# A change to a kernel

A Trainium2 kernel in Tile for eight cores. Each change is traced through the code before it is run; then its result is given, and at the end why.

## The inputs

From the reference program:

~~~python
D_MODEL = 1024
BATCH = 1
SEQ = 512
DEPTH = 1
CHUNK = 64
HEAD_DIM = 64
A_HEADS = 4
IDX_HEADS = 4
IDX_DIM = 64
TOPK_MAX = 256
A_QBLOCK = 64
B_HEADS = 4
B_PREV_CHUNKS = 8
B_REL_PAST = 256
B_REL_FUTURE = CHUNK - 1
B_REL_SIZE = B_REL_PAST + B_REL_FUTURE + 1
C_HEADS = 4
C_KV_HEADS = 2
WINDOW = 128
C_PREV_CHUNKS = WINDOW // CHUNK - 1
D_HEADS = 4
SB_QBLOCK = 128
T5_BUCKETS = 32
T5_MAX_DIST = 128
T5_HEADS = A_HEADS + C_HEADS
N_BRANCH = 4
BRANCH_WIDTH = 4 * HEAD_DIM
D_FF = -(-(8 * D_MODEL) // (3 * 256)) * 256
ALPHA = (2 * DEPTH) ** 0.25
BETA = (8 * DEPTH) ** -0.25
LN_EPS = 1e-5
NEG_INF = -1e30
IN_WIDTH = sum(IN_SIZES)
kernel_name = 'hybrid_chunk_streaming_block'
_drawn_inputs = setup_float32
def setup_float32(seed: int = 0) -> dict:
    key = jax.random.key(0)
    ks = jax.random.split(key, 14)
    def nrm(k, shape, scale):
        return jax.random.normal(k, shape, jnp.float32) * scale
    return {
        'x': nrm(ks[0], (BATCH, SEQ, D_MODEL), 1.0),
        'w_in': nrm(ks[1], (DEPTH, D_MODEL, IN_WIDTH), D_MODEL ** -0.5),
        'rel_bias_b': nrm(ks[2], (DEPTH, B_REL_SIZE, B_HEADS), 0.5),
        'sinks_c': nrm(ks[3], (DEPTH, C_HEADS), 1.0),
        'w_branch': nrm(ks[4], (DEPTH, N_BRANCH, BRANCH_WIDTH, D_MODEL), BETA * BRANCH_WIDTH ** -0.5),
        'w_out': nrm(ks[5], (DEPTH, D_MODEL, D_MODEL), BETA * D_MODEL ** -0.5),
        'ln_mix_g': 1.0 + nrm(ks[6], (DEPTH, D_MODEL), 0.02),
        'ln_mix_b': nrm(ks[7], (DEPTH, D_MODEL), 0.02),
        'w_ffn_in': nrm(ks[8], (DEPTH, D_MODEL, 2 * D_FF), D_MODEL ** -0.5),
        'w_ffn_out': nrm(ks[9], (DEPTH, D_FF, D_MODEL), BETA * D_FF ** -0.5),
        'ln_ffn_g': 1.0 + nrm(ks[10], (DEPTH, D_MODEL), 0.02),
        'ln_ffn_b': nrm(ks[11], (DEPTH, D_MODEL), 0.02),
        't5_table': nrm(ks[12], (T5_BUCKETS, T5_HEADS), 0.5),
    }
def setup_float32(seed=0):
    import zlib
    import numpy as np
    out = dict(_drawn_inputs(seed))
    spreads = {}
    factors = {'rel_bias_b': 5.977,
     'sinks_c': 22.656,
     'ln_mix_b': 2.751,
     'ln_ffn_g': 8.556,
     'ln_ffn_b': 8.278,
     't5_table': 3.354}
    for name, (base, spread) in spreads.items():
        noise = np.random.default_rng([zlib.crc32(name.encode()), seed]).standard_normal(out[name].shape)
        drawn = base * np.exp(spread * noise) if base else spread * noise
        out[name] = jnp.asarray(drawn.astype(out[name].dtype))
    for name, factor in factors.items():
        out[name] = (out[name] * factor).astype(out[name].dtype)
    return out
def setup_inputs():
    return {k: jnp.asarray(v).astype(jnp.bfloat16) for k, v in setup_float32(0).items()}
~~~

## The kernel

This version passes the check below.

~~~python
import math
import numpy as np
import ml_dtypes
from concourse import mybir
import concourse.bass as bass
from concourse.masks import make_identity
from concourse.kernels.custom_comms.mesh import (
    tile_mesh_allgather_device,
    tile_mesh_alltoall_device,
)
BF = mybir.dt.bfloat16
F = mybir.dt.float32
AF = mybir.ActivationFunctionType
OP = mybir.AluOpType
AX = mybir.AxisListType
ET = mybir.EngineType
G = [list(range(8))]
ALPHA = 2 ** 0.25
EPS = 1e-5
NEG = -1e30
ALLC = ("core_a", "core_b", "hbm")
def input_shard_spec():
    return {
        "x": (None, ALLC, None),
        "w_ffn_out": (None, ALLC, None),
    }
def _bucket(rel):
    n = np.abs(rel)
    large = 8 + (np.log(np.maximum(n, 1).astype(np.float32) / np.float32(8))
                 / np.float32(math.log(16.0)) * np.float32(8)).astype(np.int32)
    large = np.minimum(large, 15)
    return np.where(rel > 0, 16, 0) + np.where(n < 8, n, large)
def _tables():
    u = np.arange(1024)
    sel5 = np.zeros((32, 1024), np.float32)
    sel5[_bucket(np.clip(u - 511, -511, 511)), u] = 1
    k = np.arange(512)
    adm = np.zeros((8, 512), np.float32)
    cm = np.zeros((8, 128), np.float32)
    md = np.zeros((8, 128, 4, 64), np.float32)
    p = np.arange(128)
    for c in range(8):
        adm[c] = np.where(k < 64 * (c + 1), 0.0, NEG)
        for kt in range(4):
            md[c, :, kt, :] = np.where((kt * 128 + p)[:, None] < 64 * c + np.arange(64)[None, :], 0.0, NEG)
    cm[0, :64] = NEG
    sq = np.zeros((8, 128, 4, 64), np.float32)
    for c in range(8):
        for t in range(64):
            sq[c, 64 * (c % 2) + t, c // 2, t] = 0.125
    cst = np.zeros((5, 128, 128), np.float32)
    q = p % 64
    same = (q[:, None] == q[None, :])
    lo, hi = p < 64, p >= 64
    cst[0] = -1.0 * (p[:, None] >= p[None, :])
    cst[1] = same * lo[:, None] * NEG
    cst[2] = same * hi[:, None] * NEG
    cst[3] = same
    cst[4] = same & ~(lo[:, None] & hi[None, :])
    b = lambda a: np.ascontiguousarray(a.astype(ml_dtypes.bfloat16))
    return dict(sel5=b(sel5), adm=b(adm), cm=b(cm), md=b(md.reshape(8, 128, 256)), sq=b(sq.reshape(8, 128, 256)), cst=b(cst.transpose(1, 0, 2)))
def kernel(tc, ins, outs):
    nc = tc.nc
    x, w_in, wbr, wout = ins["x"], ins["w_in"], ins["w_branch"], ins["w_out"]
    wfi, wfo = ins["w_ffn_in"], ins["w_ffn_out"]
    out = outs[0]
    T = {n: nc.inline_tensor(a, name="tb_" + n) for n, a in _tables().items()}
    spid = nc.sync.partition_id()
    gpid = nc.gpsimd.partition_id()
    dma = nc.sync.dma_start
    mm, act, V_, P_, S_ = nc.tensor.matmul, nc.scalar.activation, nc.vector, nc.gpsimd, nc.scalar
    with tc.sbuf_pool(name="sb", bufs=1) as sb, tc.psum_pool(name="ps", bufs=8) as pp, \
            tc.tile_pool(name="dr", bufs=1, space=bass.MemoryType.DRAM) as dr, \
            tc.manual_schedule(engines={ET.PE, ET.Activation, ET.DVE, ET.Pool, ET.SP}):
        share = dict(og0="al0", og1="al1", x1_0="xT0", x1_1="xT1", zp="wg", sg0="rel", t2="th0", t1="th1")
        def st(shape, dt, name):
            return sb.tile(shape, dt, name=name, tag=share.get(name, name))
        def pt(shape, name, dt=F):
            return pp.tile(shape, dt, name=name, tag="ps")
        def wcols(t, c0, n):
            return t[0, :, bass.ds(c0, n)].rearrange("(k p) c -> p k c", p=128)
        def dep(a, b):
            tc.add_manual_dep(a.ins if hasattr(a, "ins") else a, (b.ins if hasattr(b, "ins") else b).name,
                              mybir.DependencyInfo(mybir.DependencyClass.Sync, mybir.DependencyReason.DATA), reason="dma order")
        class Exchange:
            def __init__(self, stream, shared):
                self.cm = tc.collective(replica_groups=G, shared_outs=shared, sems=len(shared), stream=stream)
                self.cc, self.i, self.n = self.cm.__enter__(), 0, len(shared)
            def send(self, o, i, rearrange=None):
                sem = self.cc.sems[self.i]
                pat = dict(rearrange=rearrange) if rearrange else dict(repeat="R p f -> S p R f")
                inc = self.cc.remote_dma_broadcast_einops(o, i, remote_sem=sem, **pat)
                self.cc.wait_inc(sem, inc, acquire=[o])
                self.i += 1
                if self.i == self.n:
                    self.cm.__exit__(None, None, None)
        wz = st([128, 512], BF, "wz")
        V_.memset(wz[:], 0.0)
        xc = st([128, 512], BF, "xc")
        for h in range(2):
            dma(out=xc[64 * h:64 * h + 64, :], in_=x[0, :, 512 * h:512 * h + 512])
        adma = nc.scalar.dma_start
        apid = nc.scalar.partition_id()
        wik = st([128, 8, 68], BF, "wik")
        dma(out=wik[:], in_=w_in[0, :, 1024:1092].rearrange("(k p) c -> p k c", p=128))
        wiq = st([128, 8, 256], BF, "wiq")
        dma(out=wiq[:], in_=w_in[0, :, 768:1024].rearrange("(k p) c -> p k c", p=128))
        lnr = st([128, 4, 512], BF, "lnr")
        V_.memset(lnr[:], 0.0)
        sel2 = st([128, 128], BF, "sel2")
        V_.memset(sel2[:], 0.0)
        V_.memset(sel2[0:1, 0:64], 1.0)
        V_.memset(sel2[32:33, 64:128], 1.0)
        adm2 = st([128, 256], BF, "adm2")
        for j in range(2):
            adma(out=adm2[64 * j:64 * j + 64, :],
                in_=T["adm"][bass.ds(apid, 1), 256 * j:256 * j + 256].broadcast_to([64, 256]))
        nc.scalar.preload_act_table_set("exp_and_others")
        sel5 = st([32, 1024], BF, "sel5")
        adma(out=sel5[:], in_=T["sel5"][:, :])
        t5 = st([32, 8], BF, "t5")
        adma(out=t5[:], in_=ins["t5_table"][:, :])
        rb = st([64, 5, 4], BF, "rb")
        adma(out=rb[:], in_=ins["rel_bias_b"][0, :, :].rearrange("(k p) c -> p k c", p=64))
        off4 = spid * 128 + 256 + 836 * ((spid + 6) // 8) + 512 * (spid // 4) + 256 * ((spid + 2) // 8)
        w4 = st([128, 8, 256], BF, "w4")
        def load_w4(hf):
            for g in range(2):
                i_ = dma(out=w4[:, 4 * hf:4 * hf + 4, 128 * g:128 * g + 128],
                         in_=w_in[0, 512 * hf:512 * hf + 512, bass.ds(off4 + 256 * g, 128)].rearrange("(k p) c -> p k c", p=128))
                if hf == 0 and g == 0:
                    dep(i_, i_ikc)
        xT = [st([128, 8, 4, 64], BF, f"xT{h}") for h in range(2)]
        xTf = [t[:].rearrange("p r k t -> p r (k t)") for t in xT]
        ikT = st([128, 8, 64], BF, "ikT")
        ident = st([128, 128], BF, "ident")
        make_identity(nc, ident[:])
        ex1 = Exchange("e1", [xTf[0], ikT[:], xTf[1]])
        iqz = st([128, 4, 64], BF, "iqz")
        P_.memset(iqz[:], 0.0)
        flip = st([128, 128], BF, "flip")
        P_.memset(flip[:], 0.0)
        P_.affine_select(out=flip[0:64, 0:64], in_=flip[0:64, 0:64], compare_op=OP.not_equal, fill=1.0, base=-63,
                         pattern=[[1, 64]], channel_multiplier=1)
        def warm(n, nm):
            p = pt([128, 512], "pwarm" + nm)
            for i in range(n):
                mm(p[:], lhsT=wz[:, 0:128], rhs=wz[:], start=True, stop=True)
        warm(4, "0")
        xcT = st([128, 8, 64], BF, "xcT")
        p = pt([128, 4, 2, 64], "pxT", BF)
        for k in range(4):
            nc.tensor.transpose(p[:, k, :, :].rearrange("p h t -> p (h t)"), xc[:, 128 * k:128 * k + 128], ident[:])
        V_.tensor_copy(xcT[:].rearrange("p (h k) t -> p k h t", h=2), p[:])
        V_.tensor_copy(flip[64:128, 64:128], flip[0:64, 0:64])
        ex1.send(xTf[0], xcT[:, 0:4, :].rearrange("p k t -> p (k t)"))
        pik = pt([128, 64], "pik")
        for k in range(8):
            for j in range(2):
                mm(pik[64 * j:64 * j + 64, :], lhsT=wik[:, k, 0:64], rhs=xcT[:, k, :], start=(k == 0), stop=(k == 7))
        ikc = st([128, 64], BF, "ikc")
        i_ikc = V_.tensor_copy(ikc[:], pik[:])
        ex1.send(ikT[:], ikc[:])
        ex1.send(xTf[1], xcT[:, 4:8, :].rearrange("p k t -> p (k t)"))
        al = [st([128, 8, 512], BF, f"al{m}") for m in range(2)]
        qr = st([96, 8, 64], BF, "qr")
        gT = st([128, 4, 8, 64], BF, "gT")
        gTx = gT[:].rearrange("p i (h m) t -> p (i h) m t", h=2)
        ex2 = Exchange("e2", [al[0][:], al[1][:], qr[:], gTx])
        admz = st([128, 512], BF, "admz")
        cmz = st([128, 128], BF, "cmz")
        ones = st([128, 128], BF, "ones")
        nones = st([128, 128], BF, "nones")
        ones1k = st([128, 128], BF, "ones1k")
        epst = st([128, 2], F, "epst")
        qz = {b: st([128, 2, 128], BF, "qz" + b) for b in "ABCD"}
        P_.memset(admz[:], 0.0)
        P_.memset(cmz[:], 0.0)
        P_.memset(nones[:], -1.0)
        P_.memset(ones[:], 1.0)
        P_.memset(ones1k[:], 1.0 / 1024)
        P_.memset(epst[:, 0:1], 0.0)
        P_.memset(epst[:, 1:2], EPS)
        for b in "DBCA":
            P_.memset(qz[b][:], 0.0)
        d1 = st([128, 128], BF, "d1")
        d2 = st([128, 128], BF, "d2")
        a_hi = float(np.float32(ml_dtypes.bfloat16(ALPHA)))
        a_lo = float(np.float32(ml_dtypes.bfloat16(ALPHA - a_hi)))
        P_.tensor_scalar(out=d1[:], in0=ident[:], scalar1=a_hi, scalar2=None, op0=OP.mult)
        P_.tensor_scalar(out=d2[:], in0=ident[:], scalar1=a_lo, scalar2=None, op0=OP.mult)
        warm(3, "00")
        piq = pt([128, 2, 64], "piq")
        for m in range(2):
            for k in range(8):
                mm(piq[:, m, :], lhsT=wiq[:, k, 128 * m:128 * m + 128], rhs=xcT[:, k, :], start=(k == 0), stop=(k == 7))
        for h2 in range(2):
            V_.tensor_copy(iqz[64 * h2:64 * h2 + 64, h2::2, :], piq[64 * h2:64 * h2 + 64, :, :])
        piw = pt([128, 4], "piw")
        for j in range(2):
            for k in range(8):
                mm(piw[64 * j:64 * j + 64, :], lhsT=xcT[:, k, :], rhs=wik[:, k, 64:68], start=(k == 0), stop=(k == 7))
        iw = st([128, 4], F, "iw")
        V_.tensor_copy(iw[:], piw[:])
        rel = st([128, 4, 256], F, "rel")
        S = st([128, 256], F, "S")
        for h in range(4):
            ps = pt([128, 256], f"psc{h}")
            for j in range(2):
                mm(ps[64 * j:64 * j + 64, :], lhsT=iqz[:, h, :], rhs=ikT[:, 4 * j:4 * j + 4, :], start=True, stop=True)
            act(out=rel[:, h, :], in_=ps[:], func=AF.Relu)
        for h in range(4):
            V_.scalar_tensor_tensor(out=S[:], in0=rel[:, h, :], scalar=iw[:, h:h + 1],
                                    in1=(adm2[:] if h == 0 else S[:]), op0=OP.mult, op1=OP.add)
        L = st([128, 128], F, "L")
        W = st([128, 256], F, "W")
        def topk(lo, hi):
            for it in range(lo, hi):
                V_.max(out=L[:, 8 * it:8 * it + 8], in_=(S if it == 0 else W)[:])
                if it < 15:
                    V_.match_replace(out=W[:], in_to_replace=L[:, 8 * it:8 * it + 8],
                                     in_values=(S if it == 0 else W)[:], imm_value=-3e38)
        ext5 = st([8, 1024], BF, "ext5")
        extb = st([4, 1024], BF, "extb")
        pe5 = [pt([8, 512], f"pe5{h}") for h in range(2)]
        for h in range(2):
            mm(pe5[h][:], lhsT=t5[:], rhs=sel5[:, 512 * h:512 * h + 512], start=True, stop=True)
        peb = pt([4, 320], "peb")
        for k in range(5):
            mm(peb[:, 256 - 64 * k:320 - 64 * k], lhsT=rb[:, k, :], rhs=flip[0:64, 0:64], start=True, stop=True)
        S_.copy(extb[:, 255:575], peb[:])
        S_.copy(ext5[:, 0:512], pe5[0][:])
        S_.copy(ext5[:, 512:1024], pe5[1][:])
        P_.tensor_copy(extb[:, 0:255], extb[:, 255:256].broadcast_to([4, 255]))
        P_.tensor_copy(extb[:, 575:1024], extb[:, 574:575].broadcast_to([4, 449]))
        wq = st([128, 8, 96], BF, "wq")
        load_w4(0)
        load_w4(1)
        for i, c0 in enumerate((0, 1092, 1860)):
            dma(out=wq[:, :, 32 * i:32 * i + 32], in_=wcols(w_in, spid * 32 + c0, 32))
        mneg = st([128, 4, 64], BF, "mneg")
        selq = st([128, 4, 64], BF, "selq")
        dma(out=selq[:], in_=T["sq"][bass.ds(spid, 1), :, :].rearrange("o p (k q) -> p (o k) q", k=4))
        dma(out=mneg[:], in_=T["md"][bass.ds(spid, 1), :, :].rearrange("o p (k q) -> p (o k) q", k=4))
        wg = st([128, 8, 512], BF, "wg")
        def load_wg(hf):
            return dma(out=wg[:, :, 256 * hf:256 * hf + 256], in_=wcols(w_in, spid * 512 + (3140 + 256 * hf), 256))
        load_wg(0)
        wb = st([128, 4, 2, 1024], BF, "wb")
        def load_wb(i):
            return dma(out=wb[:, i, :, :], in_=wbr[0, i, :, :].rearrange("(k p) c -> p k c", p=128))
        d5 = dr.tile([8, 1024], BF, name="d5")
        db = dr.tile([4, 1024], BF, name="db")
        dma(out=d5[:], in_=ext5[:])
        dma(out=db[:], in_=extb[:])
        dma(out=admz[0:1, :], in_=T["adm"][bass.ds(spid, 1), :])
        biA = st([128, 2, 512], BF, "biA")
        biB = st([128, 2, 512], BF, "biB")
        biC = st([128, 2, 128], BF, "biC")
        def load_bias(t, d, r0, u0, n):
            for h2 in range(2):
                a = d[r0 + h2:r0 + h2 + 1, u0:u0 + 8] if u0 is not None else d[r0 + h2:r0 + h2 + 1, bass.ds(448 - spid * 64, 8)]
                dma(out=t[64 * h2:64 * h2 + 64, :, :], in_=bass.AP(a.tensor, a.offset, [[1, 64], [2048, 2], [1, n]]))
        load_bias(biB, db, 0, None, 512)
        load_bias(biC, d5, 4, 384, 128)
        load_bias(biA, d5, 0, None, 512)
        dma(out=cmz[0:1, :], in_=T["cm"][bass.ds(spid, 1), :])
        snk = st([128, 2], BF, "snk")
        for h2 in range(2):
            dma(out=snk[64 * h2:64 * h2 + 64, :], in_=ins["sinks_c"][0:1, h2::2].broadcast_to([64, 2]))
        cst = st([128, 5, 128], BF, "cst")
        dma(out=cst[:], in_=T["cst"][:, :, :])
        ntri, ndup, m1, m2 = cst[:, 0, :], [cst[:, 1, :], cst[:, 2, :]], cst[:, 3, :], cst[:, 4, :]
        topk(0, 15)
        lnb = st([128, 4, 512], BF, "lnb")
        def ln_row(i):
            p = pt([128, 512], f"plnr{i}")
            mm(p[:], lhsT=sel2[:], rhs=lnr[:, i, :], start=True, stop=True)
            S_.copy(lnb[:, i, :], p[:])
        warm(2, "1")
        blk = [st([128, 512], BF, f"blk{m}") for m in range(2)]
        pb = [pt([128, 512], f"p4_{m}") for m in range(2)]
        for h in range(2):
            for k4 in range(4):
                k = 4 * h + k4
                mm(pb[0][:], lhsT=w4[:, k, 0:128], rhs=xT[h][:, :, k4, :], start=(k == 0), stop=(k == 7))
            for kt in range(4):
                for k4 in range(4):
                    k = 4 * h + k4
                    for j in range(2):
                        mm(pb[1][64 * j:64 * j + 64, 128 * kt:128 * kt + 128], lhsT=xT[h][:, 2 * kt + j, k4, :],
                           rhs=w4[:, k, 128:256], start=(k == 0 and kt == 0), stop=(k == 7 and kt == 3))
        S_.copy(blk[0][:], pb[0][:])
        ex2.send(al[0][:], blk[0][:])
        i_b1 = S_.copy(blk[1][:], pb[1][:])
        ex2.send(al[1][:], blk[1][:])
        pq = pt([96, 512], "pqq")
        for k in range(8):
            mm(pq[:], lhsT=wq[:, k, :], rhs=xT[k // 4][:, :, k % 4, :], start=(k == 0), stop=(k == 7))
        qs = st([96, 512], BF, "qs")
        S_.mul(qs[:], pq[:], 0.125)
        ex2.send(qr[:], qs[:].rearrange("p (s t) -> p s t", s=8), "R p S t -> S p R t")
        load_wg(1)
        i_ = load_wb(3)
        dep(i_, i_b1)
        for i in (1, 2, 0):
            load_wb(i)
        alf = [t[:].rearrange("p r t -> p (r t)") for t in al]
        def qz_D():
            p = pt([128, 2, 64], "pqD")
            for pr in range(2):
                for kt in range(4):
                    mm(p[:, pr, :], lhsT=al[1][:, 4 + pr, 128 * kt:128 * kt + 128], rhs=selq[:, kt, :],
                       start=(pr == 0 and kt == 0), stop=(pr == 1 and kt == 3))
            for h2 in range(2):
                S_.copy(qz["D"][64 * h2:64 * h2 + 64, :, 64 * h2:64 * h2 + 64], p[64 * h2:64 * h2 + 64, :, :])
        def qz_(b):
            bi = "ABC".index(b)
            for h2 in range(2):
                for hf in range(2):
                    r0 = 64 * h2 + 32 * hf
                    P_.tensor_copy(qz[b][r0:r0 + 32, :, 64 * h2:64 * h2 + 64], qr[32 * bi:32 * bi + 32, 2 * h2 + hf::4, :])
        kC = st([128, 2, 128], BF, "kC")
        vCT = st([128, 128], BF, "vCT")
        for kv in range(2):
            for h2 in range(2):
                P_.tensor_copy(kC[64 * h2:64 * h2 + 64, kv, :], alf[0][64 * kv:64 * kv + 64, bass.ds(gpid * 64 + (4 * 512 - 64), 128)])
        P_.tensor_copy(vCT[:], alf[0][:, bass.ds(gpid * 64 + (5 * 512 - 64), 128)])
        qz_("B")
        qz_("C")
        qz_("A")
        half = st([128, 128], F, "half")
        P_.tensor_scalar(out=half[:], in0=m1, scalar1=0.5, scalar2=None, op0=OP.mult)
        gt4 = st([128, 4, 512], BF, "gt4")
        th = [st([128, 512], F, f"th{i}") for i in range(2)]
        pg = {}
        def gate_mm(m, k0=0, k1=8):
            if k0 == 0:
                pg[m] = pt([128, 512], f"pg{m}")
            for k in range(k0, k1):
                mm(pg[m][:], lhsT=wg[:, k, 128 * m:128 * m + 128], rhs=xT[k // 4][:, :, k % 4, :], start=(k == 0), stop=(k == 7))
        def gate_act(m):
            act(out=th[m % 2][:], in_=pg[m][:], func=AF.Tanh, scale=0.5)
            if m < 2:
                return act(out=gt4[:, m, :], in_=th[m % 2][:], func=AF.Copy, scale=0.5, bias=0.5)
        def gate_fin(m, eng):
            return eng.tensor_scalar(out=gt4[:, m, :], in0=th[m % 2][:], scalar1=0.5, scalar2=0.5, op0=OP.mult, op1=OP.add)
        VC = st([128, 128], BF, "VC")
        oT = st([128, 4, 2, 64], BF, "oT")
        sp = [st([128, 4, 128], BF, f"sp{pr}") for pr in range(2)]
        aT = [st([128, 4, 128], BF, f"aT{pr}") for pr in range(2)]
        pD, plB, plA, pZ = {}, {}, {}, {}
        def d_z0(pr, nm, stop):
            p = pt([128, 4, 128], f"{nm}{pr}")
            mm(p[:].rearrange("p k (h q) -> p k h q", h=2), lhsT=ident[:],
               rhs=mneg[:].unsqueeze(2).broadcast_to([128, 4, 2, 64]), start=True, stop=False)
            for kt in range(4):
                mm(p[:, kt, :], lhsT=al[0][:, 6 + pr, 128 * kt:128 * kt + 128], rhs=qz["D"][:, pr, :], start=False,
                   stop=(stop and kt == 3))
            return p
        def b_logits(pr):
            plB[pr] = p = pt([128, 512], f"plB{pr}")
            mm(p[:], lhsT=flip[:], rhs=biB[:, pr, :], start=True, stop=False)
            mm(p[:], lhsT=ones[:], rhs=admz[:], start=False, stop=False)
            mm(p[:], lhsT=qz["B"][:, pr, :], rhs=al[0][:, 2 + pr, :], start=False, stop=True)
        def d_suf(pr):
            pD[pr] = p = d_z0(pr, "pD", False)
            for kt in range(4):
                for k3 in range(kt, 4):
                    mm(p[:, kt, :], lhsT=(ntri if k3 == kt else nones[:]), rhs=sp[pr][:, k3, :], start=False, stop=(kt == 3))
        for m in range(2):
            gate_mm(m)
            gate_act(m)
        def d_first(pr):
            pZ[pr] = d_z0(pr, "pZ", True)
            act(out=sp[pr][:], in_=pZ[pr][:], func=AF.Softplus)
        qz_D()
        d_first(0)
        topk(15, 16)
        L2 = st([64, 128], F, "L2")
        V_.tensor_scalar(out=L2[:], in0=L[64:128, :], scalar1=-1e29, scalar2=None, op0=OP.max)
        mx = st([64, 128], F, "mx")
        V_.tensor_tensor(out=mx[:], in0=L[0:64, :], in1=L2[:, ::-1], op=OP.max)
        thr = st([128, 1], F, "thr")
        V_.tensor_reduce(out=thr[0:64, :], in_=mx[:], axis=AX.X, op=OP.min)
        V_.tensor_copy(thr[64:128, :], thr[0:64, :])
        lt = st([128, 256], BF, "lt")
        eq = st([128, 256], BF, "eq")
        cnt = st([128, 2], F, "cnt")
        cntb = st([128, 2], BF, "cntb")
        V_.tensor_scalar(out=lt[:], in0=S[:], scalar1=thr[:], scalar2=0.0, op0=OP.is_lt, op1=OP.add, accum_out=cnt[:, 0:1])
        V_.tensor_scalar(out=eq[:], in0=S[:], scalar1=thr[:], scalar2=0.0, op0=OP.is_equal, op1=OP.add, accum_out=cnt[:, 1:2])
        V_.tensor_copy(cntb[:], cnt[:])
        d_first(1)
        nc.scalar.preload_act_table_set("exp_and_others")
        mxn, e = {}, {}
        rsm = {b: st([128, 2], F, "rsm" + b) for b in "ABC"}
        es = st([128, 2], F, "es")
        def rmax(p, nm, sink=None):
            m = st([128, 1], F, "mx" + nm)
            mxn[nm] = m[:]
            V_.tensor_reduce(out=m[:], in_=p, axis=AX.X, op=OP.max, negate=True)
            if sink is not None:
                V_.tensor_tensor(out=m[:], in0=m[:], in1=sink, op=OP.min)
        def expo(p, n, nm):
            e[nm] = st([128, n], BF, "e" + nm)
            act(out=e[nm][:], in_=p, func=AF.Exp, bias=mxn[nm], accum_out=rsm[nm[0]][:, int(nm[1]):int(nm[1]) + 1])
        def norm(b):
            if b == "C":
                V_.tensor_add(rsm[b][:], rsm[b][:], es[:])
            V_.reciprocal(rsm[b][:], rsm[b][:])
            for pr in range(2):
                V_.tensor_scalar(out=e[f"{b}{pr}"][:], in0=e[f"{b}{pr}"][:], scalar1=rsm[b][:, pr:pr + 1], scalar2=None, op0=OP.mult)
        nsnk = st([128, 2], F, "nsnk")
        V_.tensor_scalar(out=nsnk[:], in0=snk[:], scalar1=-1.0, scalar2=None, op0=OP.mult)
        b_logits(0)
        sc = st([128, 256], F, "sc")
        V_.tensor_tensor_scan(out=sc[:], data0=eq[:], data1=eq[:], initial=0.0, op0=OP.add, op1=OP.bypass)
        V_.tensor_tensor(out=sc[:], in0=sc[:], in1=eq[:], op=OP.mult)
        b_logits(1)
        pCl = pt([128, 2, 128], "plC")
        for pr in range(2):
            mm(pCl[:, pr, :], lhsT=flip[:], rhs=biC[:, pr, :], start=(pr == 0), stop=False)
            mm(pCl[:, pr, :], lhsT=ones[:], rhs=cmz[:], start=False, stop=False)
            mm(pCl[:, pr, :], lhsT=qz["C"][:, pr, :], rhs=kC[:, pr, :], start=False, stop=(pr == 1))
        for pr in range(2):
            plA[pr] = p = pt([128, 512], f"plA{pr}")
            mm(p[:], lhsT=flip[:], rhs=biA[:, pr, :], start=True, stop=False)
            mm(p[:], lhsT=qz["A"][:, pr, :], rhs=al[0][:, pr, :], start=False, stop=False)
        gate_mm(2, 0, 3)
        pc = pt([128, 1], "pcnt")
        mm(pc[:], lhsT=m1, rhs=cntb[:, 0:1], start=True, stop=False)
        mm(pc[:], lhsT=m2, rhs=cntb[:, 1:2], start=False, stop=True)
        lim = st([128, 1], F, "lim")
        V_.tensor_scalar(out=lim[:], in0=pc[:], scalar1=-384.0, scalar2=0.0, op0=OP.add, op1=OP.max)
        drop = st([128, 256], BF, "drop")
        V_.scalar_tensor_tensor(out=drop[:], in0=sc[:], scalar=lim[:], in1=lt[:], op0=OP.is_gt, op1=OP.add)
        gate_mm(2, 3, 8)
        gate_act(2)
        gate_fin(2, P_)
        rmax(plB[0][:], "B0")
        expo(plB[0][:], 512, "B0")
        rmax(plB[1][:], "B1")
        expo(plB[1][:], 512, "B1")
        mxC = st([128, 2], F, "mxC")
        V_.tensor_reduce(out=mxC[:], in_=pCl[:], axis=AX.X, op=OP.max, negate=True)
        V_.tensor_tensor(out=mxC[:], in0=mxC[:], in1=nsnk[:], op=OP.min)
        V_.tensor_tensor(out=es[:], in0=mxC[:], in1=nsnk[:], op=OP.subtract)
        for pr in range(2):
            mxn[f"C{pr}"] = mxC[:, pr:pr + 1]
        gate_mm(3, 0, 2)
        for pr in range(2):
            for j in range(2):
                mm(plA[pr][:, 256 * j:256 * j + 256], lhsT=ndup[j], rhs=drop[:], start=False, stop=(j == 1))
            rmax(plA[pr][:], f"A{pr}")
        gate_mm(3, 2, 8)
        gate_act(3)
        i_g3 = gate_fin(3, P_)
        ex2.send(gTx, gt4[:].rearrange("p m (s t) -> p m s t", s=8), "R p m S t -> S p R m t")
        for pr in range(2):
            expo(plA[pr][:], 512, f"A{pr}")
        for pr in range(2):
            d_suf(pr)
        act(out=aT[0][:], in_=pD[0][:], func=AF.Exp)
        for pr in range(2):
            expo(pCl[:, pr, :], 128, f"C{pr}")
        act(out=es[:], in_=es[:], func=AF.Exp)
        act(out=aT[1][:], in_=pD[1][:], func=AF.Exp)
        norm("B")
        norm("A")
        pVC = pt([128, 128], "pVC", BF)
        nc.tensor.transpose(pVC[:], vCT[:], ident[:])
        wo = st([128, 8, 1024], BF, "wo")
        for hf in range(4):
            i_ = dma(out=wo[:, 2 * hf:2 * hf + 2, :],
                     in_=wout[0, 256 * hf:256 * hf + 256, :].rearrange("(k p) c -> p k c", p=128))
            if hf == 0:
                for i, n in enumerate(("ln_mix_g", "ln_mix_b", "ln_ffn_g", "ln_ffn_b")):
                    for h in range(2):
                        dma(out=lnr[32 * h:32 * h + 1, i, :], in_=ins[n][:, 512 * h:512 * h + 512])
            if hf == 1:
                dep(i_, i_g3)
        wf1 = st([128, 2, 4, 736], BF, "wf1")
        wf2 = st([128, 3, 1024], BF, "wf2")
        def load_wf1(hf):
            for g in range(2):
                for h in range(2):
                    dma(out=wf1[:, hf, 2 * h:2 * h + 2, 384 * g:384 * g + 352],
                        in_=wfi[0, 512 * h + 256 * hf:512 * h + 256 * hf + 256, bass.ds(spid * 352 + 2816 * g, 352)]
                        .rearrange("(b p) c -> p b c", p=128))
            P_.tensor_copy(wf1[:, hf, :, 352:384], wf1[:, hf, :, 704:736])
        load_wf1(0)
        load_wf1(1)
        x1 = [st([128, 8, 2, 64], BF, f"x1_{h}") for h in range(4)]
        x1f = [t[:].rearrange("p r h t -> p r (h t)") for t in x1]
        ex3 = Exchange("e3", x1f)
        def branch_mm(i):
            p = pt([128, 8, 64], f"py{i}")
            for mt in range(8):
                for pr in range(2):
                    mm(p[:, mt, :], lhsT=wb[:, i, pr, 128 * mt:128 * mt + 128], rhs=oT[:, i, pr, :],
                       start=(pr == 0), stop=(pr == 1))
            return p
        yf = {i: st([128, 8, 64], BF, f"yf{i}") for i in (1, 2, 3)}
        ys = st([128, 8, 64], BF, "ys")
        eT = {}
        def tr_e(nm, n):
            p = pt([128, n // 128, 128], "pt" + nm, BF)
            for kt in range(n // 128):
                nc.tensor.transpose(p[:, kt, :], e[nm][:, 128 * kt:128 * kt + 128], ident[:])
            eT[nm] = st([128, n // 128, 128], BF, "eT" + nm)
            return p
        def pv(po, b, pr, src=None):
            for h2 in range(2):
                for kt in range(4):
                    mm(po[64 * h2:64 * h2 + 64, pr, :], lhsT=al[1][:, "AB?D".index(b) * 2 + pr, 128 * kt + 64 * h2:128 * kt + 64 * h2 + 64],
                       rhs=(eT[f"{b}{pr}"] if src is None else src)[:, kt, 64 * h2:64 * h2 + 64], start=(kt == 0), stop=(kt == 3))
        pB_ = [tr_e(f"B{pr}", 512) for pr in range(2)]
        pA_ = [tr_e(f"A{pr}", 512) for pr in range(2)]
        V_.tensor_copy(eT["B0"][:], pB_[0][:])
        S_.copy(eT["B1"][:], pB_[1][:])
        norm("C")
        V_.tensor_copy(eT["A0"][:], pA_[0][:])
        S_.copy(VC[:], pVC[:])
        poD = pt([128, 2, 64], "poD")
        for pr in range(2):
            pv(poD, "D", pr, aT[pr])
        V_.tensor_copy(oT[:, 3, :, :], poD[:])
        pc_ = [tr_e(f"C{pr}", 128) for pr in range(2)]
        for pr in range(2):
            V_.tensor_copy(eT[f"C{pr}"][:], pc_[pr][:])
        S_.copy(eT["A1"][:], pA_[1][:])
        poB = pt([128, 2, 64], "poB")
        for pr in range(2):
            pv(poB, "B", pr)
        V_.tensor_copy(oT[:, 1, :, :], poB[:])
        poC = pt([128, 2, 64], "poC")
        for pr in range(2):
            for h2 in range(2):
                mm(poC[64 * h2:64 * h2 + 64, pr, :], lhsT=VC[:, 64 * pr:64 * pr + 64],
                   rhs=eT[f"C{pr}"][:, 0, 64 * h2:64 * h2 + 64], start=True, stop=True)
        S_.copy(oT[:, 2, :, :], poC[:])
        py3 = branch_mm(3)
        V_.tensor_tensor(out=yf[3][:], in0=py3[:], in1=gT[:, 3, :, :], op=OP.mult)
        py1 = branch_mm(1)
        V_.tensor_tensor(out=yf[1][:], in0=py1[:], in1=gT[:, 1, :, :], op=OP.mult)
        V_.tensor_tensor(out=ys[:], in0=yf[3][:], in1=yf[1][:], op=OP.add)
        py2 = branch_mm(2)
        S_.copy(yf[2][:], py2[:])
        V_.tensor_tensor(out=yf[2][:], in0=yf[2][:], in1=gT[:, 2, :, :], op=OP.mult)
        V_.tensor_tensor(out=ys[:], in0=ys[:], in1=yf[2][:], op=OP.add)
        poA = pt([128, 2, 64], "poA")
        for pr in range(2):
            pv(poA, "A", pr)
        S_.copy(oT[:, 0, :, :], poA[:])
        nc.scalar.preload_act_table_set("sqrt_and_others")
        pz = pt([128, 512], "pzo")
        mm(pz[:], lhsT=d1[:], rhs=xc[:], start=True, stop=False)
        mm(pz[:], lhsT=d2[:], rhs=xc[:], start=False, stop=False)
        py0 = branch_mm(0)
        yf0 = st([128, 8, 64], BF, "yf0")
        yT = st([128, 8, 64], BF, "yT")
        for k0, k1 in ((0, 3), (3, 8)):
            V_.tensor_tensor(out=yf0[:, k0:k1, :], in0=py0[:, k0:k1, :], in1=gT[:, 0, k0:k1, :], op=OP.mult)
            V_.tensor_tensor(out=yT[:, k0:k1, :], in0=yf0[:, k0:k1, :], in1=ys[:, k0:k1, :], op=OP.add)
        ln_row(0)
        ln_row(1)
        for k in range(8):
            for h in range(2):
                mm(pz[64 * h:64 * h + 64, :], lhsT=yT[:, k, :], rhs=wo[:, k, 512 * h:512 * h + 512], start=False,
                   stop=(k == 7))
        def ln_stats(stats, n, nm):
            mv = st([128, 2], F, "mv" + nm)
            V_.bn_aggr(out=mv[:], in_=stats)
            pm = pt([128, 2], "pm" + nm)
            mm(pm[:], lhsT=half[:], rhs=mv[:], start=True, stop=True)
            if nm == "1":
                warm(6, "w3")
            av = st([128, 2], F, "av" + nm)
            V_.tensor_tensor(out=av[:], in0=pm[:], in1=epst[:], op=OP.add)
            var = st([128, 1], F, "var" + nm)
            act(out=var[:], in_=mv[:, 0:1], func=AF.Square, scale=-1.0, bias=av[:, 0:1])
            act(out=var[:], in_=var[:], func=AF.Sqrt, bias=av[:, 1:2])
            return av[:, 0:1], var
        ln_row(2)
        ln_row(3)
        bs1 = st([128, 6], F, "bs1")
        V_.bn_stats(out=bs1[:], in_=pz[:])
        mean, std = ln_stats(bs1[:], 1, "1")
        t1 = st([128, 512], F, "t1")
        rs1 = st([128, 1], F, "rs1")
        x1b = st([128, 512], BF, "x1b")
        for a in range(2):
            c = slice(256 * a, 256 * a + 256)
            V_.scalar_tensor_tensor(out=t1[:, c], in0=pz[:, c], scalar=mean, in1=lnb[:, 0, c], op0=OP.subtract, op1=OP.mult)
            if a == 0:
                V_.reciprocal(rs1[:], std[:])
            V_.scalar_tensor_tensor(out=x1b[:, c], in0=t1[:, c], scalar=rs1[:], in1=lnb[:, 1, c], op0=OP.mult, op1=OP.add)
            for b in range(2):
                c0 = 256 * a + 128 * b
                p = pt([128, 128], f"px1{a}{b}", BF)
                nc.tensor.transpose(p[:], x1b[:, c0:c0 + 128], ident[:])
                x1c = st([128, 128], BF, f"x1c{a}{b}")
                i_x1 = S_.copy(x1c[:], p[:])
                ex3.send(x1f[2 * a + b], x1c[:])
        warm(4, "w1")
        nc.scalar.preload_act_table_set("silu_and_others")
        i_ = dma(out=wf2[:, 0:2, :], in_=wfo[0, 0:256, :].rearrange("(k p) c -> p k c", p=128))
        dma(out=wf2[0:96, 2, :], in_=wfo[0, 256:352, :])
        dep(i_, i_x1)
        zrt = st([128, 4, 8, 2, 64], BF, "zr")
        zr = [zrt[:, q, :, :, :] for q in range(4)]
        ex4 = Exchange("e4", zr[:3] + [zr[3][:, :, h, :] for h in range(2)])
        x1l = st([128, 512], BF, "x1l")
        P_.tensor_scalar(out=t1[:], in0=t1[:], scalar1=rs1[:], scalar2=None, op0=OP.mult)
        P_.tensor_tensor(out=t1[:], in0=t1[:], in1=lnb[:, 1, :], op=OP.add)
        P_.tensor_tensor(out=x1l[:], in0=t1[:], in1=x1b[:], op=OP.subtract)
        hT = st([128, 3, 512], BF, "hT")
        MM = (128, 128, 96)
        c0 = {"x": 256, "y": 640, "g0": 0, "u0": 384, "g1": 128, "u1": 512}
        pf = {}
        for a in range(2):
            for n in ("x", "y", "g0", "u0", "g1", "u1"):
                if a == 0:
                    pf[n] = pt([128, 512], "pf" + n)
                for b in range(2):
                    for h in range(2):
                        first, last, rhs = a == 0 and b == 0, a == 1 and b == 1, x1[2 * a + b][:, :, h, :]
                        if n == "y":
                            mm(pf[n][64 * h:64 * h + 64, :], lhsT=wf1[:, a, 2 * h + b, 640:704], rhs=rhs, start=first, stop=last)
                        else:
                            mm(pf[n][:], lhsT=wf1[:, a, 2 * h + b, c0[n]:c0[n] + 128], rhs=rhs,
                               start=(first and h == 0), stop=(last and h == 1))
        ut = st([96, 512], F, "ut")
        sg = {m: st([128, 512], F, f"sg{m}") for m in (2, 0, 1)}
        act(out=sg[2][0:96, :], in_=pf["x"][0:96, :], func=AF.Silu)
        V_.tensor_copy(ut[64:96, :], pf["x"][96:128, :])
        V_.tensor_copy(ut[0:64, :], pf["y"][64:128, :])
        V_.tensor_tensor(out=ut[0:64, :], in0=pf["y"][0:64, :], in1=ut[0:64, :], op=OP.add)
        V_.tensor_tensor(out=hT[0:96, 2, :], in0=ut[:], in1=sg[2][0:96, :], op=OP.mult)
        for m in range(2):
            act(out=sg[m][:], in_=pf[f"g{m}"][:], func=AF.Silu)
            V_.tensor_tensor(out=hT[:, m, :], in0=pf[f"u{m}"][:], in1=sg[m][:], op=OP.mult)
        nc.scalar.preload_act_table_set("sqrt_and_others")
        po2 = {}
        def out_mm(mt, ms):
            if mt not in po2:
                po2[mt] = pt([128, 512], f"po2_{mt}")
            for m in ms:
                mm(po2[mt][:], lhsT=wf2[0:MM[m], m, 128 * mt:128 * mt + 128], rhs=hT[0:MM[m], m, :],
                   start=(m == 2), stop=(m == 1))
        out_mm(0, (2, 0))
        out_mm(4, (2, 0))
        out_mm(1, (2, 0))
        zpt = st([128, 4, 2, 512], BF, "zp")
        zp = [zpt[:, q, :, :] for q in range(4)]
        pz2 = {}
        for q in range(4):
            for h in range(2):
                mt = q + 4 * h
                out_mm(mt, (1,) if mt in (0, 4, 1) else (2, 0, 1))
                if h == 0:
                    S_.copy(zp[q][:, h, :], po2[mt][:])
                elif q < 3:
                    V_.tensor_copy(zp[q][:, h, :], po2[mt][:])
                else:
                    V_.tensor_copy(zp[q][:, h, 0:256], po2[mt][:, 0:256])
                    S_.copy(zp[q][:, h, 256:512], po2[mt][:, 256:512])
                if q == 3:
                    ex4.send(zr[q][:, :, h, :], zp[q][:, h, :].rearrange("p (s t) -> p s t", s=8), "R p S t -> S p R t")
            if q < 3:
                ex4.send(zr[q], zp[q].rearrange("p m (s t) -> p m s t", s=8), "R p m S t -> S p R m t")
        og = [st([128, 8, 256], BF, f"og{h}") for h in range(2)]
        ex5 = Exchange("e5", [og[0][:], og[1][:]])
        bs2 = st([128, 2, 6], F, "bs2")
        for q in range(4):
            a = q // 2
            if q % 2 == 0:
                pz2[a] = pt([128, 256], f"pz2{a}")
                mm(pz2[a][:], lhsT=d1[:], rhs=x1b[:, 256 * a:256 * a + 256], start=True, stop=False)
                mm(pz2[a][:], lhsT=d2[:], rhs=x1b[:, 256 * a:256 * a + 256], start=False, stop=False)
                mm(pz2[a][:], lhsT=d1[:], rhs=x1l[:, 256 * a:256 * a + 256], start=False, stop=False)
            o_ = pz2[a][:, 128 * (q % 2):128 * (q % 2) + 128]
            if q < 3:
                for r in range(8):
                    mm(o_, lhsT=zr[q][:, r, :, :], rhs=ident[:], start=False, stop=(q == 1 and r == 7))
            else:
                for h in range(2):
                    for r in range(8):
                        mm(o_[64 * h:64 * h + 64, :], lhsT=zr[q][:, r, h, :], rhs=ident[:], start=False, stop=(r == 7))
            if q % 2 == 1:
                V_.bn_stats(out=bs2[:, a, :], in_=pz2[a][:])
        mean, std = ln_stats(bs2[:], 2, "2")
        t2 = st([128, 512], F, "t2")
        rs2 = st([128, 1], F, "rs2")
        for a in range(2):
            ob = st([128, 256], BF, f"ob{a}")
            V_.scalar_tensor_tensor(out=t2[:, 256 * a:256 * a + 256], in0=pz2[a][:], scalar=mean, in1=lnb[:, 2, 256 * a:256 * a + 256],
                                    op0=OP.subtract, op1=OP.mult)
            if a == 0:
                V_.reciprocal(rs2[:], std[:])
            V_.scalar_tensor_tensor(out=ob[:], in0=t2[:, 256 * a:256 * a + 256], scalar=rs2[:], in1=lnb[:, 3, 256 * a:256 * a + 256],
                                    op0=OP.mult, op1=OP.add)
            ex5.send(og[a][:], ob[:])
            for h in range(2):
                c0 = 512 * h + 256 * a
                dma(out=out[0, :, c0:c0 + 256].rearrange("(r p) d -> p r d", p=64), in_=og[a][64 * h:64 * h + 64, :, :])
~~~

## The check

Each version is built for the chip and then run in the instruction-level simulator with its race detector on. The run must end, and the outputs must be finite and agree with the reference within bounds. A version can fail by a data race, a semaphore race, a deadlock, NaN or inf, wrong values, a read of memory that it has not written, or a refusal by the build. The simulator fills memory that was never written with NaN and refuses most reads of bytes that still belong to an earlier tile. Tile gives a tile its slot at its first write; tiles of one tag take their slots in the order in which the code first writes them, while other ready work may be reordered; a deadlock over slots is found when the kernel is built.

## Change 1, to the kernel above

~~~diff
--- before.py
+++ after.py
@@ -90,6 +90,7 @@
                 sem = self.cc.sems[self.i]
                 pat = dict(rearrange=rearrange) if rearrange else dict(repeat="R p f -> S p R f")
                 inc = self.cc.remote_dma_broadcast_einops(o, i, remote_sem=sem, **pat)
+                self.trig = self.cc.last_trigger
                 self.cc.wait_inc(sem, inc, acquire=[o])
                 self.i += 1
                 if self.i == self.n:
@@ -122,7 +123,8 @@
         adma(out=t5[:], in_=ins["t5_table"][:, :])
         rb = st([64, 5, 4], BF, "rb")
         adma(out=rb[:], in_=ins["rel_bias_b"][0, :, :].rearrange("(k p) c -> p k c", p=64))
-        off4 = spid * 128 + 256 + 836 * ((spid + 6) // 8) + 512 * (spid // 4) + 256 * ((spid + 2) // 8)
+        offq = spid * 128 + 836 * ((spid + 6) // 8) + 512 * (spid // 4)
+        off4 = offq + 256 + 256 * ((spid + 2) // 8)
         w4 = st([128, 8, 256], BF, "w4")
         def load_w4(hf):
             for g in range(2):
@@ -161,12 +163,10 @@
         ikc = st([128, 64], BF, "ikc")
         i_ikc = V_.tensor_copy(ikc[:], pik[:])
         ex1.send(ikT[:], ikc[:])
-        ex1.send(xTf[1], xcT[:, 4:8, :].rearrange("p k t -> p (k t)"))
         al = [st([128, 8, 512], BF, f"al{m}") for m in range(2)]
-        qr = st([96, 8, 64], BF, "qr")
+        qr = st([128, 8, 64], BF, "qr")
         gT = st([128, 4, 8, 64], BF, "gT")
         gTx = gT[:].rearrange("p i (h m) t -> p (i h) m t", h=2)
-        ex2 = Exchange("e2", [al[0][:], al[1][:], qr[:], gTx])
         admz = st([128, 512], BF, "admz")
         cmz = st([128, 128], BF, "cmz")
         ones = st([128, 128], BF, "ones")
@@ -195,7 +195,10 @@
             for k in range(8):
                 mm(piq[:, m, :], lhsT=wiq[:, k, 128 * m:128 * m + 128], rhs=xcT[:, k, :], start=(k == 0), stop=(k == 7))
         for h2 in range(2):
-            V_.tensor_copy(iqz[64 * h2:64 * h2 + 64, h2::2, :], piq[64 * h2:64 * h2 + 64, :, :])
+            i_iqz = V_.tensor_copy(iqz[64 * h2:64 * h2 + 64, h2::2, :], piq[64 * h2:64 * h2 + 64, :, :])
+        ex1.send(xTf[1], xcT[:, 4:8, :].rearrange("p k t -> p (k t)"))
+        dep(ex1.trig, i_iqz)
+        ex2 = Exchange("e2", [al[0][:], al[1][:], qr[:], gTx])
         piw = pt([128, 4], "piw")
         for j in range(2):
             for k in range(8):
@@ -220,6 +223,19 @@
                 if it < 15:
                     V_.match_replace(out=W[:], in_to_replace=L[:, 8 * it:8 * it + 8],
                                      in_values=(S if it == 0 else W)[:], imm_value=-3e38)
+        blk = [st([128, 512], BF, f"blk{m}") for m in range(2)]
+        pb = [pt([128, 512], f"p4_{m}") for m in range(2)]
+        def p4(h):
+            for k4 in range(4):
+                k = 4 * h + k4
+                mm(pb[0][:], lhsT=w4[:, k, 0:128], rhs=xT[h][:, :, k4, :], start=(k == 0), stop=(k == 7))
+            for kt in range(4):
+                for k4 in range(4):
+                    k = 4 * h + k4
+                    for j in range(2):
+                        mm(pb[1][64 * j:64 * j + 64, 128 * kt:128 * kt + 128], lhsT=xT[h][:, 2 * kt + j, k4, :],
+                           rhs=w4[:, k, 128:256], start=(k == 0 and kt == 0), stop=(k == 7 and kt == 3))
+        p4(0)
         ext5 = st([8, 1024], BF, "ext5")
         extb = st([4, 1024], BF, "extb")
         pe5 = [pt([8, 512], f"pe5{h}") for h in range(2)]
@@ -233,11 +249,10 @@
         S_.copy(ext5[:, 512:1024], pe5[1][:])
         P_.tensor_copy(extb[:, 0:255], extb[:, 255:256].broadcast_to([4, 255]))
         P_.tensor_copy(extb[:, 575:1024], extb[:, 574:575].broadcast_to([4, 449]))
-        wq = st([128, 8, 96], BF, "wq")
+        wq = st([128, 8, 128], BF, "wq")
         load_w4(0)
         load_w4(1)
-        for i, c0 in enumerate((0, 1092, 1860)):
-            dma(out=wq[:, :, 32 * i:32 * i + 32], in_=wcols(w_in, spid * 32 + c0, 32))
+        dma(out=wq[:], in_=wcols(w_in, offq, 128))
         mneg = st([128, 4, 64], BF, "mneg")
         selq = st([128, 4, 64], BF, "selq")
         dma(out=selq[:], in_=T["sq"][bass.ds(spid, 1), :, :].rearrange("o p (k q) -> p (o k) q", k=4))
@@ -277,27 +292,15 @@
             p = pt([128, 512], f"plnr{i}")
             mm(p[:], lhsT=sel2[:], rhs=lnr[:, i, :], start=True, stop=True)
             S_.copy(lnb[:, i, :], p[:])
-        warm(2, "1")
-        blk = [st([128, 512], BF, f"blk{m}") for m in range(2)]
-        pb = [pt([128, 512], f"p4_{m}") for m in range(2)]
-        for h in range(2):
-            for k4 in range(4):
-                k = 4 * h + k4
-                mm(pb[0][:], lhsT=w4[:, k, 0:128], rhs=xT[h][:, :, k4, :], start=(k == 0), stop=(k == 7))
-            for kt in range(4):
-                for k4 in range(4):
-                    k = 4 * h + k4
-                    for j in range(2):
-                        mm(pb[1][64 * j:64 * j + 64, 128 * kt:128 * kt + 128], lhsT=xT[h][:, 2 * kt + j, k4, :],
-                           rhs=w4[:, k, 128:256], start=(k == 0 and kt == 0), stop=(k == 7 and kt == 3))
+        p4(1)
         S_.copy(blk[0][:], pb[0][:])
         ex2.send(al[0][:], blk[0][:])
         i_b1 = S_.copy(blk[1][:], pb[1][:])
         ex2.send(al[1][:], blk[1][:])
-        pq = pt([96, 512], "pqq")
+        pq = pt([128, 512], "pqq")
         for k in range(8):
             mm(pq[:], lhsT=wq[:, k, :], rhs=xT[k // 4][:, :, k % 4, :], start=(k == 0), stop=(k == 7))
-        qs = st([96, 512], BF, "qs")
+        qs = st([128, 512], BF, "qs")
         S_.mul(qs[:], pq[:], 0.125)
         ex2.send(qr[:], qs[:].rearrange("p (s t) -> p s t", s=8), "R p S t -> S p R t")
         load_wg(1)
@@ -317,9 +320,7 @@
         def qz_(b):
             bi = "ABC".index(b)
             for h2 in range(2):
-                for hf in range(2):
-                    r0 = 64 * h2 + 32 * hf
-                    P_.tensor_copy(qz[b][r0:r0 + 32, :, 64 * h2:64 * h2 + 64], qr[32 * bi:32 * bi + 32, 2 * h2 + hf::4, :])
+                P_.tensor_copy(qz[b][64 * h2:64 * h2 + 64, :, 64 * h2:64 * h2 + 64], qr[64 * h2:64 * h2 + 64, 2 * bi:2 * bi + 2, :])
         kC = st([128, 2, 128], BF, "kC")
         vCT = st([128, 128], BF, "vCT")
         for kv in range(2):
~~~

### Trace

1. The hunks in order.
 - `Exchange.send` stores `self.trig = self.cc.last_trigger`.
 - `off4` is split into `offq` plus the rest.
 - The third `ex1.send` leaves its place after the `ikT` send. `qr` grows from 96 to 128 partitions. The creation of `ex2` moves down.
 - After the `iqz` copies come `ex1.send(xTf[1], ...)`, `dep(ex1.trig, i_iqz)` and `ex2`.
 - After `topk` is defined, `blk`, `pb` (two slots of tag "ps") and `p4(h)` appear, and `p4(0)` is called.
 - `wq` becomes [128, 8, 128], with one DMA from `offq` in place of three.
 - `warm(2, "1")` and the two-pass loop go; `p4(1)` stands there.
 - `pq`, `qs` take 128 partitions.
 - `qz_` copies 64 rows at a time from `qr`.

2. The offset. The question is whether `off4` changed value.
 - Old: `spid*128 + 256 + 836*((spid+6)//8) + 512*(spid//4) + 256*((spid+2)//8)`. New: `offq + 256 + 256*((spid + 2) // 8)`. The terms are the same.
 - `offq` by core: 0 gives 0, 1 gives 128, 2 gives 256+836=1092, 3 gives 1220, 4 gives 512+836+512=1860, 5 gives 1988, 6 gives 2116, 7 gives 2244.
 - The replaced loop used bases 0, 1092 and 1860, so cores 0-1, 2-3 and 4-5 hold the A, B and C queries. Cores 6-7 fetch other columns, ending at 2372; gate columns start at 3140, so this is within the width.

3. The layout of `qr`. Does `qz_` still find the right head?
 - Old: core r gave 32 columns per branch. Slots `2*h2+hf::4` are r = 2·h2+hf and r+4, that is head h2 for pr 0 and head h2+2 for pr 1, halves by hf.
 - New: slot `2*bi+pr` holds 128 columns, heads 2·pr and 2·pr+1 in rows 0-63 and 64-127. `qr[64*h2:64*h2+64, 2*bi:2*bi+2, :]` is therefore head 2·pr+h2. For h2=1, pr=1 this is head 3 both ways.
 - Input and output shapes are [64, 2, 64]. Slots 6 and 7 are sent and never read. The Pool copies stay in SBUF, and source and destination start on the same partition. The layout agrees.

4. `wq`, `pq`, `qs`. `wq[:, k, :]` is 128 columns, so `pq` fills 128 partitions by 512 fp32, one 2 KiB bank. `qs` has 128 rows, and the send's pattern has the same four axes. The growth is 512 bytes per partition in `wq`; `qr` and `qs` keep their bytes per partition.

5. The moved send. Could the new dependency close a cycle?
 - By the use `dep(i_, i_ikc)`, the first argument waits for the second. The trigger of `xTf[1]` thus waits for the last `iqz` copy on the Vector engine.
 - That copy needs `piq`, which reads `wiq` and `xcT`, and the Pool memset of `iqz`, written earlier. None reads `xTf[1]`, so no cycle is visible.
 - The send is `ex1`'s third of three, so `__exit__` still runs there, and `ex2` is still created after it. What `last_trigger` returns is not printed.

6. PSUM slots around `p4(0)`. `pb[0]` and `pb[1]` stay open from here to `p4(1)`. Between them come `pe5` twice and `peb`; with eight slots and prompt evacuation these fit. The accumulation flags stand: in `pb[1]`, each 64-row half gets `start` only at k=0, kt=0, and stop at k=7, kt=3. The zero region is the bank on the quadrants written, and no foreign matmul enters these banks, since slots are separate banks. Nothing breaks the group between its two parts.

7. The operands of `p4(0)`: who writes them, and where?
 - `xT[0]`: `ex1.send(xTf[0], ...)` stands earlier, with `wait_inc(..., acquire=[o])`. It is written before the read.
 - `w4`: the first matmul is `mm(pb[0][:], lhsT=w4[:, k, 0:128], rhs=xT[h][:, :, k4, :], start=(k == 0), ...)` with k=0. Its bytes come from `load_w4(0)`, whose DMA writes `out=w4[:, 4 * hf:4 * hf + 4, ...]`.
 - The definition `def load_w4(hf):` stands early, but a definition issues nothing. The two calls are `load_w4(0)` and `load_w4(1)`, after the line `wq = st([128, 8, 128], BF, "wq")`. That line comes after `ext5`, `extb`, the `pe5` and `peb` matmuls and the Pool copies, all of which follow `p4(0)`.

8. Is there any earlier write of `w4`? The line `w4 = st([128, 8, 256], BF, "w4")` only names a tile; there is no memset and no other DMA into it. In the old order the matmul loop followed both loads, after `topk(0, 15)`. The new order puts the reads of k=0 to 3 first: h=0 reads `w4[:, 0..3, :]`, 4 matmuls to `pb[0]` and 4·4·2=32 to `pb[1]`. All 36 read `w4` before any instruction has written it.

9. Could the scheduler repair this by moving the load forward? Dependencies follow the order in which instructions are traced. A read traced before a write makes the later DMA wait for the read; it never makes the read wait for the DMA. PE and SP are also under `manual_schedule`. So the load comes after the read on any schedule. The tile has no slot at all at the read, since a slot is given at the first write; whether the builder stops there or the simulator finds unwritten bytes, it is a read of memory never written.

10. `p4(1)` stands after both loads and after the `xTf[1]` send, so its operands are written. Removing `warm(2, "1")` removes only matmuls on `wz` into a scratch bank; no wait goes with it that a reader needs.

11. Weighing. The offset, the `qr` layout, the PSUM group and the moved send all hold as printed. The certain fault is `p4(0)` reading `w4` ahead of `load_w4(0)`, met on every schedule. NaN in `pb` would only follow from it. The forecast is a refusal or report of a read of never-written memory at the first matmul of `p4(0)`.

Verdict before the run: it reads memory that it has not written, or goes out of bounds (chance of passing: 3 in 100).

### Result

The version read memory that it had not written, or went out of bounds.

~~~text
concourse.bass_interp.WorkerFailure: Worker process crashed during simulation: 1 (exit code 1), 2 (exit code 1), 4 (exit code 1), 5 (exit code 1), 6 (exit code 1), 7 (exit code 1), 8 (exit code 1)
Worker 1 raised RuntimeError: Attempt to read data for sbuf tensor w4_135 (id: 16) accessed memory that's uninitialized
(The other workers' errors are in this exception's `raised`, and on stderr.)
~~~

## Trying a fix

Step 8 of the trace found this fault: the message's "uninitialized" sbuf tensor `w4_135`, reported by worker 1, is `w4`, which `p4(0)` reads before `load_w4(0)`. The loads have to be issued ahead of `p4(0)`; no other operand of it lacks its writer.

~~~diff
--- before.py
+++ after.py
@@ -236,4 +236,6 @@
                         mm(pb[1][64 * j:64 * j + 64, 128 * kt:128 * kt + 128], lhsT=xT[h][:, 2 * kt + j, k4, :],
                            rhs=w4[:, k, 128:256], start=(k == 0 and kt == 0), stop=(k == 7 and kt == 3))
+        load_w4(0)
+        load_w4(1)
         p4(0)
         ext5 = st([8, 1024], BF, "ext5")
@@ -251,6 +253,4 @@
         P_.tensor_copy(extb[:, 575:1024], extb[:, 574:575].broadcast_to([4, 449]))
         wq = st([128, 8, 128], BF, "wq")
-        load_w4(0)
-        load_w4(1)
         dma(out=wq[:], in_=wcols(w_in, offq, 128))
         mneg = st([128, 4, 64], BF, "mneg")
~~~

Both halves of `w4` are now written in program order before `p4(0)`, so its matmuls wait for the DMAs of `load_w4(0)`, whose half they read. No other sync DMA stands between the two places, so the order on that queue stays, and `i_ikc` already exists for the `dep`. `pb` holds two of eight PSUM slots across `pe5` and `peb`, which fits. What remains is the moved send with its `dep` on `last_trigger`, which the first fault may have hidden. Chance of passing: 88 in 100.

The patched version passed the check.

The pass confirms that the two loads, issued ahead of `p4(0)`, cure the fault, and that the moved send with its `dep` ran with no race or deadlock reported; the patched version was not run on a chip. The matmuls of `p4(0)` need `load_w4(0)` alone, as they read k = 0 to 3; moving `load_w4(1)` as well is not needed for the cure, and the order of the sync DMAs is the same either way. The patch gives up no part of the change. No run tested the other hunks one by one.

## Why change 1 failed

The deciding rule comes from the code's order: dependencies are recorded from the access history, so a read waits only for writes traced before it. Before the change the whole loop stood after both `load_w4` calls, and that placement protected it.

On a chip the instructions would stand in the same order, so `pb` would accumulate products of whatever SBUF held, and wrong `blk` data would go to all cores (inferred, not run).

The trace in hindsight. The forecast was right for the right cause. Steps 7 to 9 decided it, and the count of 4 + 32 = 36 matmuls reading `w4` holds. Step 9 left open whether the builder or the simulator stops; the result settles it as the simulator. Step 5 rested on `last_trigger`, which is not printed, and step 6's slot count assumed prompt evacuation. The patched version keeps the `qr` layout, the `offq` split, the moved send and the open `pb` banks, so its pass found no fault in them together, as far as the check can see.

To carry over. When a change hoists a block of matmuls to an earlier point, list each operand's writer and check that its issuing call, not its `def` or tile declaration, stands above the new place.
